# A change to a kernel

A Trainium2 kernel in raw Bass. Each change is traced through the code before it is run; then its result is given, and at the end why.

## The inputs

From the reference program:

~~~python
D_MODEL = 1024
BATCH = 1
SEQ = 512
DEPTH = 1
CHUNK = 64
N_META = 16
Q_BLOCK = 128
N_PAD = Q_BLOCK - N_META
PREFIX = N_PAD + N_META
MIX_WIDTH = D_MODEL
RET_HEADS = 4
RET_DV = (MIX_WIDTH // 2) // RET_HEADS
RET_DK = RET_DV // 2
FOX_HEADS = 8
FOX_DH = (MIX_WIDTH // 2) // FOX_HEADS
D_FF = 2816
CONV_W = 3
ROPE_BASE = 10000.0
EPS = 1e-6
NEG = -1e30
RET_QK = RET_HEADS * RET_DK
RET_V = RET_HEADS * RET_DV
FOX_W = FOX_HEADS * FOX_DH
SPLIT_POINTS = (RET_QK, 2 * RET_QK, 2 * RET_QK + RET_V, 2 * RET_QK + 2 * RET_V,
                2 * RET_QK + 2 * RET_V + FOX_W, 2 * RET_QK + 2 * RET_V + 2 * FOX_W,
                2 * RET_QK + 2 * RET_V + 3 * FOX_W)
IN_WIDTH = 2 * RET_QK + 2 * RET_V + 3 * FOX_W + FOX_HEADS
GRID_W = 64
CTX_LEN = 256
N_HEADS = 16
Q_RANK = 256
KV_RANK = 128
NOPE_DIM = 64
ROPE_DIM = 32
V_DIM = 64
ROPE_THETA = 10000.0
ATTN_SCALE = (NOPE_DIM + ROPE_DIM) ** -0.5
CONV_CH = D_MODEL
CONV_WIDTH = 31
CONV_HALF = CONV_WIDTH // 2
def setup_inputs(seed=0):
    out = dict(first_inputs(seed))
    for name, value in second_inputs(seed + 1).items():
        if name != "x":
            out[name + "_2"] = value
    return out
def setup_inputs(seed=0):
    import zlib
    import numpy as np
    out = dict(_drawn_inputs(seed))
    spreads = {}
    factors = {'ret_norm_g': 3.005,
     'conv_b': 2.776,
     'ctx_2': 3.897,
     'norm1_g_2': 6.185,
     'q_norm_g_2': 8.0,
     'kv_norm_g_2': 8.0,
     'conv_b_2': 42.561,
     'conv_ln_g_2': 27.794,
     'conv_ln_b_2': 51.421,
     'final_g_2': 8.187,
     'norm2_g_2': 4.949}
    for name, (base, spread) in spreads.items():
        noise = np.random.default_rng([zlib.crc32(name.encode()), seed]).standard_normal(out[name].shape)
        drawn = base * np.exp(spread * noise) if base else spread * noise
        out[name] = __import__('jax').numpy.asarray(drawn.astype(out[name].dtype))
    for name, factor in factors.items():
        out[name] = (out[name] * factor).astype(out[name].dtype)
    return out
~~~

## The kernel

This version passes the check below. Parts that the changes do not touch are left out, as marked.

~~~python
from collections import namedtuple
from contextlib import ExitStack
from itertools import chain as chained
import numpy as np
import concourse.bass as bass
from concourse import mybir
from concourse.alu_op_type import AluOpType as ALU
ACT = mybir.ActivationFunctionType
F32 = mybir.dt.float32
BF16 = mybir.dt.bfloat16
U32 = mybir.dt.uint32
AX_X = mybir.AxisListType.X
AX_XY = mybir.AxisListType.XY
P = 128
SEQ, D = 512, 1024
KC = D // P
NT = SEQ // P
META, PREFIX = 16, 128
NK = META + SEQ
HALF = NK // 2
EPS = 1e-6
NEG = -1e30
RH, RDK, RDV, CHUNK = 4, 64, 128, 64
FH, FDH = 8, 64
F = 2816
NF = F // P
CTX = 256
NKV = SEQ + CTX
KH = NKV // 2
KT = NKV // P
AH, NOPE, ROPE, VD = 16, 64, 32, 64
QK = NOPE + ROPE
TAPS = 31
EDGE = TAPS // 2
LEAD = 2
NA = LEAD + SEQ
NAH = NA // 2
PH, TOPK, NKEY = 8, 16, 128
NEXP = NKEY * NKEY
# ... lines 40 to 46 stand in the diff
               dw_w=TAPS * KC, dw_b=KC, ln_g=KC, ln_b=KC, cond=2 * KC, b_mod=6 * KC)
def column_places():
    at, places = 0, {}
    for name, n in COLUMNS.items():
        places[name] = (at, at + n)
        at += n
    return places, at
class Tally:
    def __init__(self, sem):
        self.sem, self.n = sem, 0
    def up(self):
        self.n += 1
        return self.sem
    def now(self):
        return self.sem, self.n
class Use:
    def __init__(self, at, pair, filled, out, before, reads, empty):
        self.at, self.pair, self.filled, self.out, self.empty = at, pair, filled, out, empty
        self.before, self.free = before, (out, before + reads)
        self.full = []
    def fill(self):
        sem = self.filled.up()
        self.full.append(self.filled.now())
        return sem
    def after(self, n):
        return self.out, self.before + n
class Psum:
    def __init__(self, tensor, filled, out):
        self.tensor, self.filled, self.out = tensor, filled, out
        self.count, self.at, self.held, self.of, self.emptied = [0] * 8, 0, set(), {}, [None] * 8
        self.own = {}
    def bank(self, n, among):
        if among:
            at = self.own.get(among, 0)
            at += at % n
            self.own[among] = at + n
            return 2 * among[at // 2 % len(among)] + at % 2
        while self.at % n or (self.at % 8) // 2 in self.held:
            self.at += 1
        self.at += n
        return (self.at - n) % 8
    def use(self, key, reads=1, n=1, among=None):
        b = self.bank(n, among)
        empty = [e for e in dict.fromkeys(self.emptied[b:b + n]) if e]
        u = Use(b // 2, self.tensor[:, b:b + n, :], self.filled[b], self.out[b], self.count[b], reads, empty)
        self.count[b] += reads
        self.emptied[b:b + n] = [u.free] * n
        self.of[key] = u
        return u
class Ring:
    def __init__(self, n):
        self.order, self.at, self.loads, self.before, self.turns = list(range(n)), 0, [0] * n, [None] * n, []
    def turn(self, load=True):
        b = self.order[self.at % len(self.order)]
        self.at += 1
        self.loads[b] += load
        self.turns.append((b, self.loads[b], self.before[b]))
        self.before[b] = len(self.turns) - 1
        return self.before[b]
def halves(ap):
    return ap.rearrange("p (a n) -> p a n", a=2)
def tiles():
    return [(NT, META, 0)] + [(j, P, META + j * P) for j in range(NT)]
def flat(ap):
    return ap.rearrange("p h k -> p (h k)")
class Kernel:
    def mod_unit(self, m):
        return 8 + 2 * m
    def weight(self, unit):
        return self.wring[self.ring.turns[unit][0]]
    def arrived(self, unit):
        b, loads, before = self.ring.turns[unit]
        return self.sem.ld_weights[b], 16 * loads
    def picks(self, b):
        return self.order[b][2] * TOPK
    def picks_before(self, b):
        return sum(self.picks(n) for n in range(b))
    def groups(self, b):
        n = self.picks(b)
# ... lines 126 to 132 stand in the diff
        for b, (i, h0, nh) in enumerate(self.order):
            for j0, size in self.groups(b):
                for _ in range(size):
                    pick = len(self.taken)
                    if self.by_pool(pick):
                        on_pool += 1
                        self.taken.append((self.sem.pooled, on_pool))
                    else:
                        on_tensor += 1
                        self.by_tensor.append(pick)
                        self.taken.append((self.sem.picked, on_tensor))
            if h0 + nh == PH:
                on_tensor += i < 2
                self.tile_done.append((self.sem.picked, on_tensor))
    def all_taken(self, n):
        return [max(t for t in self.taken[:n] if t[0] is sem) for sem in (self.sem.picked, self.sem.pooled) if any(t[0] is sem for t in self.taken[:n])]
    def steps(self, b):
        return 2 if self.picks(b) < 4 * TOPK or b == 4 else 1
# ... lines 151 to 168 stand in the diff
        return self.qT[r // 8][:, (r % 8) * 2 * P:(r % 8 + 1) * 2 * P]
Work = namedtuple("Work", "cq ckv rope Q turn V probs probsT")
def memory(k):
    nc = k.nc
    base = -(-nc.sbuf_base // 64) * 64
    def at(name, word, shape, dt=F32):
        return nc.alloc_sbuf_tensor_at(name, shape, dt, offset=base + 4 * word)
    k.ident = at("ident", 0, [P, P])
    k.ident16 = at("ident16", 128, [P, P], BF16)
    k.ones = at("ones", 192, [P, P])
    k.eps = at("eps", 320, [P, 1])
    k.places, n_columns = column_places()
    k.cols = at("cols", 328, [P, n_columns])
    k.x = at("x", 784, [P, NT, D])
    k.spare_row = at("spare_row", 4880, [P, D])
    k.stat = at("stat", 5904, [P, 3, 8])
    k.wring = [at(f"weights{i}", 5928 + UNIT * i, [P, UNIT]) for i in range(3)]
    k.xm = k.spare_row[0:META, :]
    k.mixedT = at("mixedT", 18216, [P, KC, NK])
    k.xnT = at("xnT", 22440, [P, KC, NK])
    k.rv = at("rv", 26664, [P, NT + 1, RH * RDV])
    k.fv = at("fv", 29224, [P, NT + 1, FH * FDH])
    k.rqk = at("rqk", 31784, [P, 4, NK])
    k.fqk = at("fqk", 33896, [P, 8, NK])
    k.silu_rg = at("silu_rg", 38120, [P, RH, NK])
    k.xn1 = at("xn1", 40232, [P, NT, D])
    k.xnm1 = at("xnm1", 44328, [META, D])
    k.scratch1 = at("scratch1", 45352, [P, D])
    k.raw = [at(f"raw{i}", 40232 + NK * i, [P, NK]) for i in range(2)]
    k.turned = [at(f"turned{i}", 41288 + NK * i, [P, NK]) for i in range(2)]
    k.wide = [at(f"wide{i}", 42344 + NK * i, [P, NK]) for i in range(2)]
    scoresT0 = at("scoresT0", 43400, [P, NT + 1, NK])
    k.scoresT = [scoresT0[:], k.xnT[:, 0:NT + 1, :]]
    k.swap1 = at("swap1", 46376, [P, P])
    k.wff = at("wff", 46504, [P, KC, FH])
    k.fb = at("fb", 46568, [FH, 1])
    k.sel = at("sel", 46576, [FH, FH, P])
    k.diag = at("diag", 47600, [P, RH, P])
    k.causal = at("causal", 48112, [P, P])
# ... lines 208 to 262 left out
    BH = PH // 2
# ... lines 264 to 266 left out
    k.subkeys = at("subkeys", 25384, [P, 2 * PH, NKEY])
# ... lines 268 to 271 left out
    k.top = at("top", 52264, [P, 2 * BH, TOPK])
    k.topi = at("topi", 52392, [P, 2 * BH, TOPK], U32)
    k.topf = at("topf", 52520, [P, 2 * BH, TOPK])
    k.best = at("best", 52648, [P, BH, TOPK])
    k.besti = at("besti", 52712, [P, BH, TOPK], U32)
    k.part = at("part", 52776, [P, 2, BH, TOPK], U32)
    k.partf = at("partf", 52904, [P, 2, BH, TOPK])
    k.picked = at("picked", 53032, [P, 2, BH, TOPK])
    k.gsum = at("gsum", 53160, [P, 2, BH])
    k.count16 = at("count16", 53168, [P, TOPK])
    picks = BH * TOPK
    small = [328 + picks * i for i in range(7)] + [128]
    k.expert = [at(f"expert{i}", small[i], [P, picks], U32) for i in range(2)]
    k.gate = [at(f"gate{i}", small[2 + i], [P, BH, TOPK]) for i in range(2)]
# ... lines 286 to 291 left out
def tensor_program(k):
# ... lines 293 to 304 left out
        unit = k.ring.turn()
# ... lines 306 to 332 left out
    def in_projection():
        for key, dst in (("rv", k.rv), ("fv", k.fv)):
# ... lines 335 to 341 left out
            k.ring_done[unit] = u.full[-1]
        pe.wait_ge(s.ld_mixer, 64)
        project("forget", k.wff, 0, k.xnT, FH)
        unit, w = weights(KC, 512)
        for j in range(4):
            u = project(("rqk", j), w, j * P, k.xnT)
            k.ring_done[unit] = u.full[-1]
# ... lines 349 to 353 left out
        unit, w = weights(KC, 512)
        for j in range(RH):
            u = project(("rg", j), w, j * P, k.xnT)
        k.ring_done[unit] = u.full[-1]
        for half in range(2):
# ... lines 359 to 361 left out
            k.ring_done[unit] = u.full[-1]
    def retention():
        def scores(h):
            rows = slice((h % 2) * RDK, (h % 2) * RDK + RDK)
# ... lines 366 to 403 left out
    def fox():
# ... lines 405 to 409 left out
        def scores(c):
# ... lines 411 to 416 left out
            rows = [slice(0, FDH), slice(FDH, P)]
# ... lines 418 to 444 left out
        def values(p):
# ... lines 446 to 448 left out
            for j, n, at in tiles()[1:] + tiles()[:1]:
                for h in (2 * p, 2 * p + 1):
                    rows = slice((h % 2) * FDH, (h % 2) * FDH + FDH)
# ... lines 452 to 456 left out
            for h in (2 * p, 2 * p + 1):
                rows = slice((h % 2) * FDH, (h % 2) * FDH + FDH)
# ... lines 459 to 477 left out
    def out_projection():
# ... lines 479 to 481 left out
        for half in range(2):
# ... lines 483 to 486 left out
            k.ring_done[unit] = u.full[-1]
# ... lines 488 to 495 left out
    def ffn_up():
# ... lines 497 to 502 left out
        for u_ in range(NF // 2):
# ... lines 504 to 516 left out
            k.ring_done[unit] = u.full[-1]
            k.ring.turn()
            mod_finish(u_)
    def ffn_down():
        splits = [(0, 8), (8, 16), (16, NF)]
        for half in range(2):
# ... lines 523 to 525 left out
            for n, (f0, f1) in enumerate(splits):
# ... lines 527 to 539 left out
                k.ring_done[unit] = u.full[-1] if n == len(splits) - 1 else None
                if n < len(splits) - 1:
                    last.then_inc(s.down_read)
                    k.ring_done[unit] = (s.down_read, 2 * half + n + 1)
# ... lines 544 to 550 left out
    def conv_in():
        for i in range(NT):
            pe.wait_ge(*ps.of["hT", i].free)
        for u_ in range(4):
# ... lines 555 to 561 left out
            k.ring_done[unit] = u.full[-1]
        for u_ in range(3):
            gates(u_)
    def gates(u_):
        unit, w = weights(KC, 512)
# ... lines 567 to 569 left out
        k.ring_done[unit] = u.full[-1]
    def latents_and_norm():
        unit, w = weights(KC, 416)
# ... lines 573 to 592 left out
        k.ring_done[unit] = u.full[-1]
# ... lines 594 to 599 left out
    def conv_out():
        for u_ in range(2):
# ... lines 602 to 609 left out
            k.ring_done[unit] = u.full[-1]
# ... lines 611 to 619 left out
    def attention(g):
# ... lines 621 to 630 left out
        def queries(q, parts):
# ... lines 632 to 635 left out
            if q == AH // 4 - 1 and v == 3:
                k.ring_done[unit_q] = u.full[-1]
# ... lines 638 to 642 left out
        def value_rows(p):
# ... lines 644 to 648 left out
            if p == AH // 2 - 1:
                k.ring_done[unit_kv] = u.full[-1]
# ... lines 651 to 663 left out
            last.then_inc(u.fill())
        def transposes(c):
            L = my.probs[c % len(my.probs)]
            u = take(("a_t", g, c), n=2, among=for_turned)
            pe.wait_ge(s.a_p, 32 * g + c + 1)
            for j in range(KT):
                last = pe.transpose(u.pair[:, j // 3, (j % 3) * P:(j % 3 + 1) * P], L[:, j * P:(j + 1) * P], ident[:])
            last.then_inc(u.fill())
        def values(p):
            V, PT = my.V[p % len(my.V)], my.probsT[p % len(my.probsT)]
            u = take(("a_v", g, p), among=for_rest)
            pe.wait_ge(*ps.of["v", g, p].free)
            for c in range(4 * p, 4 * p + 4):
                pe.wait_ge(*ps.of["a_t", g, c].free)
            for j in range(KT):
                for a in range(2):
                    last = pe.matmul(u.pair[a * VD:(a + 1) * VD, 0, 0:PAIR], V[:, j, a * VD:(a + 1) * VD], PT[:, j, a * PAIR:(a + 1) * PAIR],
                                     start=j == 0, stop=j == KT - 1)
            last.then_inc(u.fill())
            return u
        queries(0, range(4))
        yield
        keys(0)
        yield
        yield from k.gap(2)
        for c in range(len(items) + 4):
            if g and 0 <= c - 3 < len(items):
                transposes(c - 3)
            if c < len(items):
                h, i = items[c]
                scores(c)
                if c % 4 == 1 and h + 2 < AH:
                    keys(h // 2 + 1)
                if c % 4 == 2 and h // 4 + 1 < AH // 4:
                    queries(h // 4 + 1, (0, 1) if c % 8 == 2 else (2, 3))
            if g == 0 and 0 <= c - 3 < len(items):
                transposes(c - 3)
            if c >= 4 and c % 4 == 0:
                value_rows(c // 4 - 1)
# ... lines 703 to 713 stand in the diff
                n = 4 * u_ + v
                u = take(("o", g, n))
                for c in range(KC):
# ... lines 717 to 726 stand in the diff
            unit, w = weights(KC, 512)
            if half == 0:
                pe.wait_ge(s.merged, KC * (g + 1))
            for i in tiles_:
                u = take(("out2", half, i))
                for c in range(KC):
# ... lines 733 to 743 stand in the diff
            unit, w = weights(KC, 512)
            for v in range(4):
                u = take(("pq", g, 4 * u_ + v))
# ... lines 747 to 757 stand in the diff
        yield from k.gap(2)
        yield from out2(g, tiles_)
        yield from k.gap(4)
        for i in tiles_:
            pe.wait_ge(s.h2, i + 1)
            turn(("h2T", i), k.h2[:, i, :])
            yield "turn"
        yield from k.gap(2)
        yield from queries2(g, tiles_)
    def mod_row(i):
        u = take(("row", i), n=2)
        pe.wait_ge(s.spread, i + 1)
        for a in range(2):
            last = pe.matmul(u.pair[:, a, :], k.ones[:], k.spare_row[:, a * 512:(a + 1) * 512], start=True, stop=True)
        last.then_inc(u.fill())
    def first_tile():
# ... lines 774 to 786 stand in the diff
        if b == 0:
            pe.wait_ge(s.ld_sub, 16)
        for u_ in range(nh // 2):
            u = take(("route", b, u_), among=(1,) if 0 < b < 4 else None)
            for r in range(2 * h0 + 4 * u_, 2 * h0 + 4 * u_ + 4):
                pe.wait_ge(*ps.of["pq", i // 2, r].free)
                last = pe.matmul(u.pair[:, 0, (r % 4) * P:(r % 4 + 1) * P], k.q(r, i), k.subkeys[:, r, :], start=True, stop=True)
            last.then_inc(u.fill())
    def peer():
        late = chained(attention(1), dense(1))
        pick = n = 0
        for b, (i, h0, nh) in enumerate(k.order):
            last_batch = h0 + nh == PH
            if h0 == 0:
                acc = take(("peer", i), n=2, among=(i % 2,))
                ps.held.add(acc.at)
            for g, (j0, size) in enumerate(k.groups(b)):
                for j in range(j0, j0 + size):
                    slot, loads, before = k.gathers[pick]
                    if not k.by_pool(pick):
                        pe.wait_ge(s.diag, n + 1)
                        pe.wait_ge(s.ld_slot[slot], 16 * loads)
                        for half in range(2):
                            last = pe.matmul(acc.pair[:, half, :], k.diags[n % 8], k.slots[slot][:, D + half * 512:D + (half + 1) * 512],
                                             start=h0 == 0 and j == 0, stop=i > 1 and last_batch and j == nh * TOPK - 1)
                        last.then_inc(s.picked)
                        n += 1
                    pick += 1
                if g == k.route_begins(b) and b + 1 < len(k.order):
                    route(b + 1)
                next(late, None)
            if last_batch and i < 2:
                pe.wait_ge(*max(t for t in k.taken[:pick] if t[0] is s.pooled))
                for half in range(2):
                    last = pe.matmul(acc.pair[:, half, :], ident[:], k.sums[i][:, half * 512:(half + 1) * 512], start=False, stop=True)
                last.then_inc(s.picked)
            if last_batch:
                ps.held.discard(acc.at)
    norm1()
# ... lines 826 to 838 left out
def scalar_program(k):
# ... lines 840 to 1061 left out
    def attention(g):
# ... lines 1063 to 1080 left out
            if g == 0 and p == 1:
                act.wait_ge(s.hold_merged, 16)
            act.activation(halves(K[0:NOPE, 0, :]), u.pair[0:NOPE, :, 0:KH], ACT.Copy)
            act.activation(halves(K[0:NOPE, 1, :]), u.pair[NOPE:P, :, 0:KH], ACT.Copy).then_inc(u.out)
        def value_rows(p):
            n = len(my.V)
            if p >= n:
                act.wait_ge(*of["a_v", g, p - n].full[-1])
            copy_out(("v", g, p), my.V[p % n].rearrange("p (a j) n -> p a (j n)", a=2), of["v", g, p].pair[:, :, 0:KH])
        scale2 = QK ** -0.5
        def exps(c):
            n = len(my.probs)
            L, st = my.probs[c % n], k.mstat[:, c % 4, :]
            if c >= n:
                act.wait_ge(*of["a_t", g, c - n].full[-1])
            act.wait_ge(s.a_nm, 32 * g + c + 1)
            copy_out(("a_s", g, c), halves(L), of["a_s", g, c].pair[:, :, 0:KH], ACT.Exp, bias=st[:, 1:2], scale=scale2, accum_out=st[:, 2:3])
        def transposes(c):
            h, i = items[c]
            n = len(my.probsT)
            if c >= 4 * n and c % 4 == 0:
                act.wait_ge(*of["a_v", g, c // 4 - n].full[-1])
            at = h % 2 * PAIR + i % 2 * P
            copy_out(("a_t", g, c), my.probsT[c // 4 % n][:, :, at:at + P].rearrange("p (a j) t -> p a j t", a=2),
                     of["a_t", g, c].pair[:, :, 0:KH].rearrange("p a (j t) -> p a j t", t=P))
        queries(0)
        yield
        keys(0)
        yield
        yield from k.gap(2)
        for c in range(len(items) + 4):
            if c < len(items):
                h, i = items[c]
                exps(c)
                if c % 4 == 1 and h + 2 < AH:
                    keys(h // 2 + 1)
                if c % 8 == 2 and h // 4 + 1 < AH // 4:
                    queries(h // 4 + 1)
            if 0 <= c - 3 < len(items):
                transposes(c - 3)
# ... lines 1121 to 1126 stand in the diff
    def rows():
        act.wait_ge(*of["a_v", 0, AH // 2 - 1].full[-1])
        load(k.final[:], "norm2_g", s.ld_norm2)
        load(k.subkeys[:], "sub_keys", s.ld_sub)
        load(k.count16[:], "count16", s.ld_count)
        for i in range(NT):
            copy_out(("row", i), halves(k.mod_rows[i]), of["row", i].pair)
            if i == 1:
                hold("rows", of["row", i].free, s.hold_rows)
        act.wait_ge(s.hold_merged, 16)
        act.dma_start(k.work[1].rope, A["rope2"][:, :, PAIR:SEQ]).then_inc(s.ld_rope2, 16)
# ... lines 1138 to 1145 stand in the diff
                rstd(("norm4", tiles_[n]), k.x[:, tiles_[n], :], P, tiles_[n], k.h2[:, tiles_[n], :])
            yield
        for i in tiles_:
            turn(("h2T", i), k.grouped[:, g, :, (i % 2) * P:(i % 2 + 1) * P], [k.ones[:, 0:1]] * KC)
# ... lines 1150 to 1156 stand in the diff
        i, h0, nh = k.order[b]
        if b:
            act.wait_ge(s.gated, b)
        for u_ in range(nh // 2):
            copy_out(("route", b, u_), k.scores[:, 4 * u_:4 * u_ + 4, :].rearrange("p r k -> p (r k)"), of["route", b, u_].pair[:, 0, :])
        for _ in range(12 + (k.steps(b - 1) if b else 0)):
            yield
        g = flat(k.gate[b % 2][:, 0:nh, :])
        act.wait_ge(s.gate_logits, b + 1)
        act.activation(g, g, ACT.Exp).then_inc(s.gate_exp)
        yield
    def finish_tile(i):
        yield
        yield
        act.wait_ge(s.x5, i + 1)
        rstd(("last", i), k.x[:, i, :], P, i, k.h2[:, i, :])
        yield
    def first_tile():
        rows()
# ... lines 1176 to 1182 stand in the diff
            pass
    def peer():
        late = k.lagging(chained(attention(1), dense(1)))
        pick = group = n = 0
        for b, (i, h0, nh) in enumerate(k.order):
            beside = k.beside(b, 2, finish_tile, route)
            cf, hid = k.coef[b % 2], k.hidden[b % 2]
            for j0, size in k.groups(b):
                group += 1
                act.wait_ge(s.hidden, group)
                act.activation(cf[:, j0:j0 + size], hid[:, j0:j0 + size], ACT.Gelu).then_inc(s.gelu)
                act.wait_ge(s.coef, group)
                for j in range(j0, j0 + size):
                    if not k.by_pool(pick):
                        if n > 7:
                            act.wait_ge(*k.taken[k.by_tensor[n - 8]])
                        act.activation(k.diags[n % 8], k.ident[:], ACT.Copy, scale=cf[:, j:j + 1]).then_inc(s.diag)
                        n += 1
                    else:
                        slot, loads, before = k.gathers[pick]
                        row = k.slots[slot][:, D:2 * D]
                        act.wait_ge(s.ld_slot[slot], 16 * loads)
                        act.activation(row, row, ACT.Copy, scale=cf[:, j:j + 1]).then_inc(s.scaled)
                    pick += 1
                for _ in range(k.steps(b)):
                    next(beside, None)
                next(late, None)
            for _ in beside:
                pass
        for _ in finish_tile(NT - 1):
            pass
    loads()
    norm1()
    in_projection()
    retention()
    fox()
    ffn_up()
    ffn_down()
    conv_in()
    latents_and_norm()
# ... lines 1223 to 1227 left out
def vector_program(k):
# ... lines 1229 to 1235 left out
    def turn(key, dst, scale, shift=None):
        u = of[key]
        dve.wait_ge(*u.full[0])
        for c in range(4):
            part = u.pair[:, 0, c * P:(c + 1) * P]
            if shift:
                ins = dve.tensor_scalar(dst[:, c, :], part, scale[c], shift[c], ALU.mult, ALU.add)
            else:
                ins = dve.tensor_scalar(dst[:, c, :], part, scale[c], None, ALU.mult)
# ... lines 1245 to 1358 left out
    def out_projection():
        for half in range(2):
            cut = slice(half * 512, (half + 1) * 512)
            for i, n, at in tiles():
                u = of["out", half, i]
                dst = k.xm[:, cut] if i == NT else k.x[:, i, cut]
                dve.wait_ge(*u.full[-1])
                dve.tensor_tensor(dst, dst, u.pair[0:n, 0, :], ALU.add).then_inc(u.out)
    def mod_sums(m):
        unit = k.mod_unit(m)
# ... lines 1369 to 1380 left out
        k.ring_done[unit] = (s.mod_sum, q + 1)
# ... lines 1382 to 1415 left out
    def ffn_down():
# ... lines 1417 to 1428 left out
        for half in range(2):
            cut = slice(half * 512, (half + 1) * 512)
            for i in range(NT):
                u = of["down", half, i // 2]
                dve.wait_ge(*u.full[i % 2])
                dve.tensor_tensor(k.x[:, i, cut], k.x[:, i, cut], u.pair[:, i % 2, :], ALU.add).then_inc(u.out)
# ... lines 1435 to 1444 left out
    def conv_in():
        def convolve(channels):
            step = {}
            for n in channels:
                dve.wait_ge(*of["glu_y", n].free)
            for j in range(TAPS):
                for n in channels:
# ... lines 1452 to 1454 left out
                    else:
                        dve.wait_ge(*step[n])
                        ins = dve.scalar_tensor_tensor(acc, src, col(k, "dw_w", j * KC + n), acc, ALU.mult, ALU.add)
                        ins.then_inc(v.up() if j < TAPS - 1 else s.conv)
                    step[n] = v.now()
# ... lines 1460 to 1487 left out
    def query_norm():
# ... lines 1489 to 1493 left out
        for x in range(2):
            for g in range(2):
                cut = slice(g * PAIR, (g + 1) * PAIR)
                ins = dve.scalar_tensor_tensor(k.work[g].cq[:, x, :], k.cq[:, x, cut], col(k, "q_g", x), root[:, cut], ALU.mult, ALU.mult)
# ... lines 1498 to 1515 left out
    def attention(g):
        my, items = k.work[g], k.heads_order[g]
        scale2 = QK ** -0.5
        if g:
            dve.wait_ge(*of["pq", 0, 2 * PH - 1].full[-1])
            dve.wait_ge(s.hold_rows, 16)
            dve.wait_ge(s.hold_sig, 16)
            dve.wait_ge(s.ld_rope2, 48)
        def queries(q):
            same, cross = my.turn
            for part, n in ((same, 0), (cross, 1)):
                u = of["q", g, q, 2 + n]
                dve.wait_ge(*u.full[-1])
                dve.tensor_tensor(part, u.pair[:, 0, 0:PAIR], my.rope[:, n, :], ALU.mult).then_inc(u.out)
                dve.wait_ge(*u.free)
            for j in range(4):
                ins = dve.tensor_tensor(my.Q[(4 * q + j) % 8][R, :], same[j * ROPE:(j + 1) * ROPE, :], cross[j * ROPE:(j + 1) * ROPE, :], ALU.add)
            ins.then_inc(s.q_rope)
        def maxima(c):
            u, st = of["a_s", g, c], k.mstat[:, c % 4, :]
            dve.wait_ge(*u.full[-1])
            dve.tensor_reduce(st[:, 0:1], u.pair[:, :, 0:KH], AX_XY, ALU.max).then_inc(v.up())
            dve.wait_ge(*v.now())
            dve.tensor_scalar(st[:, 1:2], st[:, 0:1], -scale2, None, ALU.mult).then_inc(s.a_nm)
        def weights(c):
            L, st = my.probs[c % len(my.probs)], k.mstat[:, c % 4, :]
            dve.wait_ge(*of["a_s", g, c].free)
            dve.reciprocal(st[:, 3:4], st[:, 2:3]).then_inc(v.up())
            dve.wait_ge(*v.now())
            dve.tensor_scalar(L, L, st[:, 3:4], None, ALU.mult).then_inc(s.a_p)
        def values(p):
            u = of["a_v", g, p]
            dve.wait_ge(*u.full[-1])
            dve.tensor_copy(k.heads[:, 2 * g:2 * g + 2, p, :], u.pair[:, 0, 0:PAIR].rearrange("p (i n) -> p i n", i=2)).then_inc(u.out)
        queries(0)
        yield
        yield from k.gap(3)
        for c in range(len(items) + 4):
            if c < len(items):
                h, i = items[c]
                maxima(c)
                if c % 8 == 6 and h // 4 + 1 < AH // 4:
                    queries(h // 4 + 1)
            if 0 <= c - 1 < len(items):
                weights(c - 1)
# ... lines 1561 to 1566 stand in the diff
        if g and n == 0:
            dve.wait_ge(s.back_sig, 16)
            dve.wait_ge(s.back_merged, 16)
        dve.wait_ge(*u.full[-1])
        dve.tensor_tensor(gate, u.pair[:, 0, 0:PAIR], gate, ALU.mult).then_inc(u.out)
        dve.wait_ge(*u.free)
        dve.tensor_tensor(both, both, gate, ALU.add).then_inc(s.merged)
    def add_out2(half, i):
        u, cut = of["out2", half, i], slice(half * 512, (half + 1) * 512)
        dve.wait_ge(*u.full[-1])
        dve.tensor_tensor(k.h2[:, i, cut], u.pair[:, 0, :], k.g1[:, cut], ALU.mult).then_inc(u.out)
        dve.wait_ge(*u.free)
        dve.tensor_tensor(k.x[:, i, cut], k.x[:, i, cut], k.h2[:, i, cut], ALU.add).then_inc(s.x4)
    def norm4(i):
        r = inverse(P, i, ("norm4", i))
        dve.scalar_tensor_tensor(k.h2[:, i, :], k.x[:, i, :], r, k.sc2, ALU.mult, ALU.mult).then_inc(v.up())
        dve.wait_ge(*v.now())
        dve.tensor_tensor(k.h2[:, i, :], k.h2[:, i, :], k.sh2, ALU.add).then_inc(s.h2)
# ... lines 1585 to 1591 stand in the diff
        if g:
            dve.wait_ge(s.back_x, 16)
# ... lines 1594 to 1600 stand in the diff
            dve.wait_ge(s.back_norm, 16)
        for n in range(4):
            if 0 < n <= len(tiles_):
                norm4(tiles_[n - 1])
            yield
# ... lines 1606 to 1612 stand in the diff
        dve.tensor_tensor(k.spare_row[:].rearrange("p (c n) -> p c n", c=KC), k.ident[:].unsqueeze(1).to_broadcast([P, KC, P]),
                          k.modc[:, 0, (2 + i) * KC:(3 + i) * KC].unsqueeze(2).to_broadcast([P, KC, P]), ALU.mult).then_inc(s.spread)
    def first_tile():
        seen = 0
# ... lines 1617 to 1625 stand in the diff
                dve.scalar_tensor_tensor(k.sc2, k.sc2, 1.0, k.final[:], ALU.add, ALU.mult).then_inc(s.gain2)
                dve.wait_ge(s.gain2, 1)
        for _ in route(0):
            pass
    def top16(n, row, left, values, index):
        for r in range(n):
            dve.max(values[:, r, 0:8], row(r)).then_inc(v.up())
        done = v.now()
        yield
        dve.wait_ge(*done)
        for r in range(n):
            dve.max_index(index[:, r, 0:8], values[:, r, 0:8], row(r)).then_inc(v.up())
        yield
        for r in range(n):
            dve.match_replace(left(r), values[:, r, 0:8], row(r), LOW).then_inc(v.up())
        done = v.now()
        yield
        dve.wait_ge(*done)
        for r in range(n):
            dve.max(values[:, r, 8:16], left(r)).then_inc(v.up())
        done = v.now()
        yield
        dve.wait_ge(*done)
        for r in range(n):
            dve.max_index(index[:, r, 8:16], values[:, r, 8:16], left(r)).then_inc(v.up())
        done = v.now()
        yield
        dve.wait_ge(*done)
    def route(b):
        i, h0, nh = k.order[b]
        grid = [P, nh, TOPK, TOPK]
        top, topi, topf = (t[:, 0:2 * nh, :] for t in (k.top, k.topi, k.topf))
        best, besti = k.best[:, 0:nh, :], k.besti[:, 0:nh, :]
        part, partf, picked = (t[:, :, 0:nh, :] for t in (k.part, k.partf, k.picked))
        cand_rows, rest_rows = k.cand[:, 0:nh], k.rest[:, 0:nh]
        cand, rest = (t.rearrange("p h (a b) -> p h a b", a=TOPK) for t in (cand_rows, rest_rows))
        g, e = k.gate[b % 2][:, 0:nh, :], k.expert[b % 2][:, 0:nh * TOPK]
        yield
        for u_ in range(nh // 2):
            dve.wait_ge(*of["route", b, u_].free)
        yield from top16(2 * nh, lambda r: k.scores[:, r, :], lambda r: k.left[:, r, :], top, topi)
# ... lines 1667 to 1672 left out
        yield from top16(nh, lambda r: cand_rows[:, r, :], lambda r: rest_rows[:, r, :], best, besti)
# ... lines 1674 to 1676 left out
        dve.tensor_tensor(g, best, best[:, :, 0:1].to_broadcast([P, nh, TOPK]), ALU.subtract).then_inc(s.gate_logits)
        dve.tensor_scalar(flat(part[:, 0]), flat(besti), 4, None, ALU.logical_shift_right).then_inc(v.up())
        dve.tensor_scalar(flat(part[:, 1]), flat(besti), 15, None, ALU.bitwise_and).then_inc(v.up())
        dve.wait_ge(*v.now())
        dve.tensor_copy(partf, part).then_inc(v.up())
# ... lines 1682 to 1705 left out
        dve.tensor_tensor(g, g, k.gsum[:, 1, 0:nh].unsqueeze(2).to_broadcast([P, nh, TOPK]), ALU.mult).then_inc(s.gated)
# ... lines 1707 to 1718 left out
    def peer():
        late = k.lagging(chained(attention(1), dense(1)))
        pick = group = 0
        for b, (i, h0, nh) in enumerate(k.order):
            beside = k.beside(b, 3, finish_tile, route)
            hid, cf, g = k.hidden[b % 2], k.coef[b % 2], flat(k.gate[b % 2][:, 0:nh, :])
            for j0, size in k.groups(b):
                group += 1
                cut = slice(j0, j0 + size)
                for j in range(j0, j0 + size):
                    at, loads, before = k.gathers[pick]
# ... lines 1730 to 1732 left out
                    pick += 1
# ... lines 1734 to 1737 left out
                dve.tensor_tensor(cf[:, cut], cf[:, cut], g[:, cut], ALU.mult).then_inc(s.coef)
                for _ in range(k.steps(b)):
                    next(beside, None)
                next(late, None)
            for _ in beside:
                pass
        for _ in finish_tile(NT - 1):
            pass
    norm1()
    in_projection()
    retention()
    fox()
    out_projection()
    ffn_up()
    ffn_down()
    conv_in()
    layer_norm()
    conv_out()
    for _ in attention(0):
        pass
    first_tile()
    peer()
def gpsimd_program(k):
    pool, s, of = k.nc.gpsimd, k.sem, k.psum.of
    pool.memset(k.ones[:], 1.0).then_inc(s.ones)
    pool.memset(k.eps[:], EPS).then_inc(s.ones)
    pool.wait_ge(*of["up_b", NF - 1].free)
    pool.wait_ge(*of["mod", 15].full[-1])
    pool.memset(k.padded[:, :, 0:EDGE], 0.0).then_inc(s.pad)
    pool.memset(k.padded[:, :, EDGE + SEQ:], 0.0).then_inc(s.pad)
    pool.wait_ge(s.kr, 1)
    pool.wait_ge(s.feature, 3)
    pool.tensor_copy(k.K[0][R, 1, :], k.kr[R, :]).then_inc(s.kr_copied)
    pool.wait_ge(s.hold_merged, 16)
    for a in range(2):
        pool.tensor_copy(k.K[1][R, a, :], k.kr[R, :]).then_inc(s.kr_copied)
    pool.wait_ge(s.kr_copied, 3)
    pool.wait_ge(s.hold_sig, 16)
    pool.tensor_copy(k.work[1].ckv, k.ckv).then_inc(s.ckv_moved)
    pool.wait_ge(s.ckv_moved, 1)
# ... lines 1778 to 1784 stand in the diff
            else:
                pool.wait_ge(*of["a_v", 1, AH // 2 - 1].full[-1])
            pool.tensor_copy(k.sums[i][:], row).then_inc(s.pooled)
        else:
            pool.tensor_tensor(k.sums[i][:], k.sums[i][:], row, ALU.add).then_inc(s.pooled)
    pick = 0
    for b, (i, h0, nh) in enumerate(k.order):
        pool.wait_ge(s.expert, b + 1)
        for j in range(nh * TOPK):
            slot, loads, before = k.gathers[pick]
            if before is not None:
                if k.by_pool(before):
                    add_row(before)
                pool.wait_ge(*k.taken[before])
            elif slot == 0:
                pool.wait_ge(*of["out2", 0, 1].full[-1])
            elif slot > 5 and slot % 2 == 0:
                pool.wait_ge(*k.ring_done[k.ring.before[slot // 2 - 3]])
            pool.indirect_dma_start(k.slots[slot], None, k.A["experts"], bass.IndirectOffsetOnAxis(ap=k.expert[b % 2][:, j:j + 1], axis=0))\
                .then_inc(s.ld_slot[slot], 16)
            pick += 1
def sync_program(k):
    sp, s, A = k.nc.sync, k.sem, k.A
    ring = [0]
    def weights(name, unit, n=UNIT):
        buffer, loads, before = k.ring.turns[ring[0]]
        ring[0] += 1
        if before is not None:
            sp.wait_ge(*k.ring_done[before])
        sp.dma_start(k.wring[buffer][:, 0:n], A[name][unit][:, 0:n]).then_inc(s.ld_weights[buffer], 16)
    for i in range(NT):
        sp.dma_start(k.x[:, i, :], A["x"][i * P:(i + 1) * P, :]).then_inc(s.ld_x[i], 16)
    sp.dma_start(k.xm, A["meta"]).then_inc(s.ld_meta, 16)
    weights("w_in_v", 0)
    weights("w_in_v", 1)
    weights("w_in_t", 0)
    for j in range(4):
        if j > 1:
            sp.wait_ge(s.rqk, j - 1)
        sp.dma_start(k.rope1[j % 2][:], A["rope1"][j]).then_inc(s.ld_rope1[j % 2], 16)
    for unit in range(1, 4):
        weights("w_in_t", unit)
    for unit in range(2):
        weights("w_out", unit)
    weights("w_mod", 0)
    for unit in range(NF // 2):
        weights("w_up", unit)
        weights("w_mod", unit + 1)
    for unit in range(6):
        weights("w_down", unit, (6 if unit % 3 == 2 else 8) * 512)
    for unit in range(1, 8):
# ... lines 1836 to 1838 left out
    for unit in range(2):
# ... lines 1840 to 1848 left out
        for unit in range(2):
# ... lines 1850 to 1857 left out
        for unit in range(2):
# ... lines 1859 to 1862 left out
        for unit in range(4):
# ... lines 1864 to 1873 left out
def program(nc, A, out):
    with ExitStack() as stack:
# ... lines 1876 to 1885 left out
        k.ring, k.ring_done, k.rooted = Ring(3), {}, {}
        k.late = [[0, 1], [2, 3]]
        k.logits = k.wide + k.turned
        k.fox_items = [(h + a, *tile) for h in range(0, FH, 2) for tile in tiles() for a in range(2)]
        k.heads_order = [[(h + a, i) for h in range(0, AH, 2) for i in tiles_ for a in range(2)] for tiles_ in k.late]
# ... lines 1891 to 1896 left out
        for pick in range(PH * TOPK * NT):
            slot = pick % 6 if pick < NARROW else (pick - NARROW) % 10
            count[slot] += 1
            k.gathers.append((slot, count[slot], busy.get(slot)))
            busy[slot] = pick
        k.count_picks()
        sums = [(half, i) for tiles_ in k.late for half in range(2) for i in tiles_]
# ... lines 1904 to 1909 left out
def constants():
# ... lines 1911 to 1953 left out
    c["count16"] = np.repeat(np.arange(TOPK, dtype=np.float32)[None], P, axis=0)
# ... lines 1955 to 1964 left out
def arrange(i):
# ... lines 1966 to 2001 left out
    uq = np.concatenate([part.reshape(256, -1) for part in (uq[:, :, 0:NOPE], uq[:, :, NOPE:], uq[:, :, NOPE:][:, :, other])], axis=1)
# ... lines 2003 to 2010 left out
    a["sub_keys"] = f["sub_keys_2"][0].reshape(2 * PH, NKEY, P).transpose(2, 0, 1)
    a["experts"] = np.concatenate([f["u_experts_2"][0], f["v_experts_2"][0]], axis=1)
    return {k: np.ascontiguousarray(v) for k, v in a.items()}
def kernel(**inputs):
    import concourse.bacc as bacc
    from concourse.bass_utils import run_bass_kernel_spmd
# ... lines 2017 to 2024 left out
~~~

## The check

Each version is built for the chip and then run in the instruction-level simulator with its race detector on. The run must end, and the outputs must be finite and agree with the reference within bounds. A version can fail by a data race, a semaphore race, a deadlock, NaN or inf, wrong values, a read of memory that it has not written, or a refusal by the build. The simulator fills memory that was never written with NaN and refuses most reads of bytes that still belong to an earlier tile.

## Change 1, to the kernel above

~~~diff
--- before.py
+++ after.py
@@ -40,7 +40,7 @@
 UNIT = 4096
 BANK = 512
 LOW = -3.0e38
-NARROW = 352
+NARROW = 256
 R = slice(NOPE, QK)
 PAIR = 2 * P
 COLUMNS = dict(attn_g=KC, ret_g=RH, ffn_g=KC, conv_w=3 * NF, conv_b=NF, norm1_g=KC, q_g=2, kv_g=1,
@@ -126,7 +126,7 @@
         pairs = [(j, 2) for j in range(0, n, 2)]
         return pairs[:-1] + [(n - 2, 1), (n - 1, 1)] if b == len(self.order) - 1 else pairs
     def by_pool(self, pick):
-        return pick < 2 * PH * TOPK and pick % 4 == 3 and pick % (PH * TOPK) < PH * TOPK - 16
+        return pick < 2 * PH * TOPK and pick % 2 == 1 and pick % (PH * TOPK) < PH * TOPK - 16
     def count_picks(self):
         self.taken, self.by_tensor, self.tile_done = [], [], []
         on_tensor = on_pool = 0
@@ -151,18 +151,19 @@
     def finishes(self, b):
         return b > 0 and self.order[b - 1][1] + self.order[b - 1][2] == PH
     def route_begins(self, b):
-        return 13 if b == 4 else 3 if self.finishes(b) else 0
+        return 4 if b == 4 else 3 if self.finishes(b) else 0
     def beside(self, b, behind, finish_tile, route):
         ends = finish_tile(self.order[b - 1][0]) if self.finishes(b) else ()
         rest = (self.route_begins(b) + behind) * self.steps(b) - (3 if self.finishes(b) else 0)
         return chained(ends, range(rest), route(b + 1) if b + 1 < len(self.order) else ())
     def gap(self, n):
         return range(n)
+    def breath(self, g, c):
+        return range(g * (c % 2))
     def lagging(self, steps):
         return chained(range(2), steps)
     def dense_steps(self, g):
-        n = len(self.late[g])
-        return (KC + 2 * 4 + 2 * PH + 1) * n + 8
+        return KC + 4 * 2 + 2 * PH + 2 + 8
     def q(self, r, tile):
         return self.q_group(0, r)[:, tile % 2 * P:(tile % 2 + 1) * P]
     def q_group(self, g, r):
@@ -703,11 +704,12 @@
             if c >= 4 and c % 4 == 3:
                 u = values((c - 4) // 4)
             yield
+            yield from k.breath(g, c)
         if g == 0:
             k.ring_done[k.lent] = u.full[-1]
         yield from k.gap(2)
     def merge(g, tiles_):
-        cut, part = slice(tiles_[0], tiles_[-1] + 1), KC // len(tiles_)
+        cut = slice(tiles_[0], tiles_[-1] + 1)
         for u_ in range(2):
             unit, w = weights(KC, 512)
             for v in range(4):
@@ -717,10 +719,8 @@
                     if n == 0:
                         pe.wait_ge(*ps.of["a_v", g, c].free)
                     last = pe.matmul(u.pair[:, 0, 0:len(tiles_) * P], w[:, c, v * P:(v + 1) * P], k.heads[:, cut, c, :], start=c == 0, stop=c == KC - 1)
-                    if c == KC - 1:
-                        last.then_inc(u.fill())
-                    if c % part == part - 1:
-                        yield "o"
+                last.then_inc(u.fill())
+                yield "o"
             k.ring_done[unit] = u.full[-1]
     def out2(g, tiles_):
         for half in range(2):
@@ -733,11 +733,10 @@
                     last = pe.matmul(u.pair[:, 0, :], k.grouped[:, g, c, (i % 2) * P:(i % 2 + 1) * P], w[:, c, :], start=c == 0, stop=c == KC - 1)
                     if c == KC - 1:
                         last.then_inc(u.fill())
-                    if c % 2:
+                    if c % 4 == 3:
                         yield "out2"
             k.ring_done[unit] = u.full[-1]
     def queries2(g, tiles_):
-        part = KC // len(tiles_)
         for i in tiles_:
             pe.wait_ge(*ps.of["h2T", i].free)
         for u_ in range(4):
@@ -747,11 +746,9 @@
                 for c in range(KC):
                     last = pe.matmul(u.pair[:, 0, 0:len(tiles_) * P], w[:, c, v * P:(v + 1) * P], k.grouped[:, g, c, :],
                                      start=c == 0, stop=c == KC - 1)
-                    if c == KC - 1:
-                        last.then_inc(u.fill())
-                        k.ring_done[unit] = u.full[-1]
-                    if c % part == part - 1:
-                        yield "pq"
+                last.then_inc(u.fill())
+                k.ring_done[unit] = u.full[-1]
+                yield "pq"
     def dense(g):
         tiles_ = k.late[g]
         yield from merge(g, tiles_)
@@ -774,13 +771,13 @@
         seen = {}
         for step in dense(0):
             seen[step] = seen.get(step, 0) + 1
-            if step == "o" and seen[step] % 4 == 0:
-                mod_row(seen[step] // 4 - 1)
-            if step == "o" and seen[step] == 2 * KC:
+            if step == "o" and seen[step] % 2 == 0:
+                mod_row(seen[step] // 2 - 1)
+            if step == "o" and seen[step] == KC:
                 k.ring.order, k.ring.at = [2, 0, 1, 0], 0
-            if step == "out2" and seen[step] == 2 * KC:
+            if step == "out2" and seen[step] == KC:
                 k.ring.order, k.ring.at = [1, 0], 0
-            if step == "pq" and seen[step] == 8:
+            if step == "pq" and seen[step] == 4:
                 route(0)
     def route(b):
         i, h0, nh = k.order[b]
@@ -1121,6 +1118,7 @@
             if c >= 4 and c % 4 == 0:
                 value_rows(c // 4 - 1)
             yield
+            yield from k.breath(g, c)
         if g:
             load(k.final[:], "final_g", s.ld_final2)
         yield from k.gap(2)
@@ -1138,8 +1136,7 @@
         hold("norm", (s.gain2, 1), s.hold_norm)
     def dense(g):
         tiles_ = k.late[g]
-        yield from k.gap(KC * len(tiles_) + 2)
-        yield from k.gap(KC * len(tiles_))
+        yield from k.gap(KC + 2 + 4 * len(tiles_))
         for n in range(4):
             if n < len(tiles_):
                 act.wait_ge(s.x4, k.x4_count[1, tiles_[n]])
@@ -1150,7 +1147,6 @@
             yield
         yield from k.gap(2)
         for r in range(2 * PH):
-            yield from k.gap(len(tiles_) - 1)
             copy_out(("pq", g, r), k.q_group(g, r), of["pq", g, r].pair[:, 0, 0:len(tiles_) * P])
             yield
     def route(b):
@@ -1176,7 +1172,7 @@
         seen = 0
         for _ in dense(0):
             seen += 1
-            if seen == k.dense_steps(0) - 24:
+            if seen == k.dense_steps(0) - 12:
                 routing = route(0)
                 next(routing)
         for _ in routing:
@@ -1561,6 +1557,7 @@
             if c >= 4 and c % 4 == 3:
                 values((c - 4) // 4)
             yield
+            yield from k.breath(g, c)
         yield from k.gap(2)
     def merge(g, n):
         u, gate, both = of["o", g, n], k.sig_a[:, g, n, :], k.grouped[:, g, n, :]
@@ -1585,7 +1582,6 @@
     def dense(g):
         tiles_ = k.late[g]
         for n in range(KC):
-            yield from k.gap(len(tiles_) - 1)
             merge(g, n)
             yield
         yield from k.gap(2)
@@ -1594,7 +1590,7 @@
             dve.wait_ge(s.back_rows, 16)
         for half in range(2):
             for i in tiles_:
-                yield from k.gap(3)
+                yield from k.gap(1)
                 add_out2(half, i)
                 yield
         if g:
@@ -1606,7 +1602,7 @@
         for i in tiles_:
             turn(("h2T", i), k.grouped[:, g, :, (i % 2) * P:(i % 2 + 1) * P], [k.ones[:, 0:1]] * KC)
             yield
-        yield from k.gap(2 + 2 * PH * len(tiles_))
+        yield from k.gap(2 + 2 * PH)
     def mod_row(i):
         if i:
             dve.wait_ge(*of["row", i - 1].full[-1])
@@ -1617,9 +1613,9 @@
         mod_row(0)
         for _ in dense(0):
             seen += 1
-            if seen in (4, 8, 12):
-                mod_row(seen // 4)
-            if seen == 2 * KC:
+            if seen in (2, 4, 6):
+                mod_row(seen // 2)
+            if seen == KC:
                 dve.wait_ge(s.ld_norm2, 16)
                 for i in range(NT):
                     dve.wait_ge(*of["row", i].free)
@@ -1778,7 +1774,7 @@
     def add_row(pick):
         i, row = pick // (PH * TOPK), k.slots[k.gathers[pick][0]][:, D:2 * D]
         pool.wait_ge(s.scaled, k.taken[pick][1])
-        if pick % (PH * TOPK) == 3:
+        if not any(k.by_pool(p) for p in range(i * PH * TOPK, pick)):
             if i == 0:
                 pool.wait_ge(s.hold_norm, 16)
                 pool.wait_ge(s.h2, 2)
~~~

### Trace

1. The hunks in order.
 - `NARROW` 352→256: slot map, `ld_slot`, `wring` 0 and 1.
 - `by_pool` takes odd picks: `picked`/`pooled`/`scaled`, `sums`, diags.
 - `route_begins(4)` 13→4. `breath` adds idle steps. `dense_steps` is 42.
 - PE `merge`, `out2`, `queries2` yield less often; `first_tile` triggers change.
 - ACT and DVE gaps and triggers are rescaled.
 - Pool's first-add test is generalised.

2. Step counts of `dense`.
 - PE: merge 8, gap 2, out2 2·2·2=8, gap 4, turns 2, gap 2, pq 16, total 42.
 - ACT: gap 8+2+8=18, four norm steps, 2 turns, gap 2, 16 copies, total 42.
 - DVE: 8, 2, 4·2=8, 4, 2, 18, total 42.
 All equal `KC + 8 + 16 + 2 + 8`. The three streams stay aligned.

3. Does `first_tile` still trigger correctly? PE emits `mod_row` 0..3 after "o" 2, 4, 6, 8, formerly yields 4, 8, 12, 16, so the same chunks. DVE writes spread 1 up front, then `mod_row(1..3)` after merges 2, 4, 6, each waiting for the previous row's full. PE row 3 needs spread 4, which DVE posts after merge 6 and row 2. At `seen == KC` DVE waits for the rows' copies, and ACT makes those in `rows()` before its dense steps. The ring order changes at the last "o" and the last "out2", as before. "pq" 4 means r=0..3 exist for `route(0)`; ACT's step 42-12=30 is 26+4, after copying those four. The order of PSUM takes is unchanged. No cycle.

4. Moved fills. In `merge` and `queries2`, `last.then_inc(u.fill())` now follows the c loop, so it sits on the matmul with c=7, once per v. `ring_done[unit]` is set after it. The same instruction carries the increment. `part` has no printed reader left.

5. Tensor/Pool split. The accumulation starts with `start=h0 == 0 and j == 0`; pick 0 of each tile is even, hence on PE, and clears the bank before the others add. The pool picks of tile 0 are 1,3,...,111, of tile 1 129,...,239. `count_picks` uses the same predicate, so counts agree. The first add for tile 0 is pick 1 (range(0,1) holds no pool pick), for tile 1 pick 129; both use `tensor_copy`, so `sums` is never read before it is written. The Trainium skill's GPSIMD page says consecutive Pool instructions are no barrier; every `add_row(before)` is followed by `pool.wait_ge(*k.taken[before])` on `pooled`, which orders successive adds as well as the slot's next gather.

6. Order of adds around the new `NARROW`. Below 256 `before` is pick-6, monotone. Picks 256..259 reuse 252..255, then 260 and 261 reuse 250 and 251. Out of order, but 250..255 are 122..127 modulo 128, not pool picks. Pool pick 239 is added at gather 245. PE waits at tile ends for 111 (added at gather 117) and 239, both before the final picks 127 and 255.

7. Slots 6..9. Pick 262 is the first in slot 6, 264 in slot 8; each waits `ring_done[ring.before[0 or 1]]`, the last PE read of that weight buffer; slots 7 and 9 follow in Pool order. Can PE reach that read without pick 262? Attention(1) takes 1+1+2+36+18+2=60 steps, dense 42, total 102. One step per group of two picks ends at group index 101, pick 203. It can. The weights' loads completed before those matmuls read them.

8. `sums[1]`. Pool waits `a_v,1,7` before the add of pick 129, at gather 135. PE emits `values(7)` at c=35: 4+35+17+1=57th step, group 56, picks to 113. It needs ACT's `transposes(31)` at c=34: 56th step plus lag 2, group index 57. ACT group 57 needs gathers 114 and 115, whose slots free after 108 and 109, PE group 54. The diagonal ring reaches back eight tensor picks, so it is also clear. Closed.

9. PSUM pair 1 at group 64. "o" 0..3 of dense(1) now occupy groups 60..63, and tile 1's accumulator takes pair 1 at group 64. If a bank there holds "o" 3, DVE frees it at group 65, picks 130 and 131, whose slots need 124 and 125, already taken. Then "o" 4 might take pair 0 and wait for tile 0's evacuation; DVE's `finish_tile` has three items, groups 64..66, while PE's progress through pick 129 permits gathers through 135, group 67. The beside item precedes the late merge in each DVE group, so merge 4 at group 66 is behind the evacuation. The body of DVE's `finish_tile` is left out; its position comes from the 3 in `beside`. The Trainium skill notes that PE matmuls complete in program order, which these bank hand-offs rely on.

10. `k.final` reload. ACT issues `load(k.final[:], "final_g", ...)` at its 59th attention step plus lag 2, group 60. Tile 0's finish begins at group 64. The breath leaves room, with no wait pointing forward.

11. Route 5. `order` is left out; special b=4 and heads capped at `BH`=4 fit picks 192..255. PE's route(5) is emitted at group 96+4=100, after 100 late steps; pq steps are 87..102, so r 0..13 exist and r 0..7 suffice. ACT copied r=7 at group 95. ACT and DVE starts shift together (12 and 14 rest items), keeping their former relation at `gate_logits`.

12. Query overwrite. `q` always reads `q_group(0, r)`, and the printed return ignores g, so `pq,1` copies replace tile 1's queries. Is the last tile-1 route read earlier? route(4) stands at group 64+3=67; `pq,1,0` at group 86 on the same PE, and ACT waits for that later matmul's increment. Closed. `expert[1]` and `gate[1]` rewritten by route(5) were last used by b=3, whose gathers DVE already consumed.

13. Restored data. DVE's waits for `back_sig`, `back_merged` move from group 45 to 62, the out2 waits from about 62 to 72, `back_norm` from 78 to 80. All become later; the sync lines themselves are left out. In dense(1), merged 16 (DVE relative step 10) precedes PE step 11, and norm4 at 22 and 23 precedes the turns at 23 and 24.

14. Weighing: no race, missing write or cycle was found. The riskiest new access is the gather into slot 6 at pick 262 over `wring[0]`, closed by `pool.wait_ge(*k.ring_done[k.ring.before[slot // 2 - 3]])`; the tightest liveness point is the bank hand-off at group 64. The forecast is a pass, with residual doubt in the omitted finish and sync lines.

Verdict before the run: it passes the check (chance of passing: 83 in 100).

### Result

The version passed the check. It also gave the right result on a Trainium2 chip.

## Why change 1 passed

A near version read memory that it had not written, or went out of bounds:

~~~text
RuntimeError: Attempt to read data for sbuf tensor sums0_155 (id: 112) accessed memory that's potentially conflicting with
  - hcT_98 (line 176, 
~~~

From that version to this one:

~~~diff
--- before.py
+++ after.py
@@ -1775,5 +1775,5 @@
         i, row = pick // (PH * TOPK), k.slots[k.gathers[pick][0]][:, D:2 * D]
         pool.wait_ge(s.scaled, k.taken[pick][1])
-        if pick % (PH * TOPK) == 3:
+        if not any(k.by_pool(p) for p in range(i * PH * TOPK, pick)):
             if i == 0:
                 pool.wait_ge(s.hold_norm, 16)
~~~

The most exposed place is the first touch of `k.sums[i]` by Pool. The new `by_pool` takes odd picks, so the first pool pick of a tile is 1 modulo 128, formerly 3. `if not any(k.by_pool(p) for p in range(i * PH * TOPK, pick)):` finds none before pick 1 or pick 129. Those two therefore take `tensor_copy`, which writes `sums` without reading it, after the waits for `hold_norm` and `h2`, or for `a_v`. Pick 3 and later then add.

The near version kept `== 3`. Pick 1 then falls to `tensor_tensor`, which reads `k.sums[0]` before anything has written it and skips both waits. The message fits: a read of `sums0_155` conflicts with `hcT_98`, whose bytes were there before. The message names the tensors, so pick 1 is the likely instruction. Had that read been let through, the copy at pick 3 would still have discarded pick 1's row (not run).

The deciding rule comes from the code: the first accumulate of each tile must be a write. The checker's rule against reading another tensor's bytes appears in the message. Successive Pool adds stay ordered by `pool.wait_ge(*k.taken[before])`, in line with the GPSIMD page of the Trainium skill.

The trace in hindsight. The forecast was right. Step 5 decided it: it recomputed pool picks 1..111 and 129..239 and tied both first adds to `tensor_copy`, which is exactly the line the near version lacked. The recount covered the 42 dense steps, the 60 attention steps, group 56 for `values(7)`, the slot reuse 252..255 then 250 and 251, and the moves of DVE's waits from group 45 to 62, 62 to 72 and 78 to 80. No conclusion proved false, but steps 8 and 9 credit PE with picks 109 and 129, which `by_pool` gives to Pool: their slots free by `add_row` after ACT's `scaled`, at gathers 115 and 135. ACT scales pick 109 in its group 54, so the ordering in step 8 still holds. Steps 9, 11 and 13 leaned on the left-out `finish_tile` body on DVE, `order` and the sync lines. The passing runs show no deadlock at group 64 and no stale restore in this version. Step 14 named other places as riskiest, although step 5 had already closed the one that broke.

To carry over. When a change alters which picks an engine accumulates, recompute the first pick of each tile and check that the test for the initial copy, and the waits inside its branch, still select exactly that pick.
